# A change to a kernel

A Trainium2 kernel in raw Bass. Each change is traced through the code before it is run; then its result is given, and at the end why.

## The inputs

From the reference program:

~~~python
D_MODEL = 1024
BATCH = 1
SEQ = 1024
DEPTH = 1
HEAD_DIM = 64
MIX_WIDTH = D_MODEL
A_WIDTH = MIX_WIDTH // 2
A_Q_HEADS = A_WIDTH // HEAD_DIM
A_KV_HEADS = A_Q_HEADS // 4
A_GROUP = A_Q_HEADS // A_KV_HEADS
A_KV_WIDTH = A_KV_HEADS * HEAD_DIM
WINDOW = 128
BLOCK = 128
SPAN = BLOCK + 2 * WINDOW
B_WIDTH = MIX_WIDTH - A_WIDTH
B_HEADS = B_WIDTH // (2 * HEAD_DIM)
B_VDIM = 2 * HEAD_DIM
ROPE_THETA = 10000.0
EPS = 1e-6
SCALE = 1.0 / math.sqrt(HEAD_DIM)
NEG = -1e30
IN_SIZES = (A_WIDTH, A_KV_WIDTH, A_KV_WIDTH, A_WIDTH, B_WIDTH, B_WIDTH, B_WIDTH, B_WIDTH)
IN_WIDTH = sum(IN_SIZES)
IN_SPLITS = tuple(int(v) for v in np.cumsum(IN_SIZES)[:-1])
kernel_name = "hymba_swa_sink_diffattn_adaln_encoder"
_drawn_inputs = setup_inputs
def setup_inputs(seed: int = 0) -> dict:
    key = jax.random.key(seed)
    ks = jax.random.split(key, 20)
    f32 = jnp.float32
    nrm = lambda k, shape, s: jax.random.normal(k, shape, f32) * s
    L = DEPTH
    return {
        "x": nrm(ks[0], (BATCH, SEQ, D_MODEL), 1.0),
        "c": nrm(ks[1], (BATCH, D_MODEL), 1.0),
        "positions": (jnp.arange(SEQ, dtype=jnp.int32)[None, :]
                      + jax.random.randint(ks[2], (BATCH, 1), 0, 4096, dtype=jnp.int32)),
        "w_ada": nrm(ks[3], (L, D_MODEL, 3 * D_MODEL), D_MODEL ** -0.5),
        "b_ada": nrm(ks[4], (L, 3 * D_MODEL), 0.02),
        "norm_gain": 1.0 + nrm(ks[5], (L, D_MODEL), 0.05),
        "w_in": nrm(ks[6], (L, D_MODEL, IN_WIDTH), D_MODEL ** -0.5),
        "q_norm_a": 1.0 + nrm(ks[7], (L, HEAD_DIM), 0.05),
        "k_norm_a": 1.0 + nrm(ks[8], (L, HEAD_DIM), 0.05),
        "sink_a": nrm(ks[9], (L, A_Q_HEADS), 0.5),
        "q_norm_b": 1.0 + nrm(ks[10], (L, HEAD_DIM), 0.05),
        "k_norm_b": 1.0 + nrm(ks[11], (L, HEAD_DIM), 0.05),
        "lambda_q1": nrm(ks[12], (L, HEAD_DIM), 0.1),
        "lambda_k1": nrm(ks[13], (L, HEAD_DIM), 0.1),
        "lambda_q2": nrm(ks[14], (L, HEAD_DIM), 0.1),
        "lambda_k2": nrm(ks[15], (L, HEAD_DIM), 0.1),
        "subln_gain": 1.0 + nrm(ks[16], (L, B_VDIM), 0.05),
        "w_out": nrm(ks[17], (L, MIX_WIDTH, D_MODEL), MIX_WIDTH ** -0.5),
    }
def setup_inputs(seed=0):
    import zlib
    import numpy as np
    out = dict(_drawn_inputs(seed))
    spreads = {}
    factors = {'b_ada': 3.169,
     'norm_gain': 3.053,
     'q_norm_a': 8.0,
     'k_norm_a': 8.0,
     'sink_a': 8.0,
     'q_norm_b': 8.0,
     'k_norm_b': 8.0,
     'lambda_q1': 8.0,
     'lambda_k1': 6.333,
     'lambda_q2': 64.0,
     'lambda_k2': 8.0,
     'subln_gain': 3.91}
    for name, (base, spread) in spreads.items():
        noise = np.random.default_rng([zlib.crc32(name.encode()), seed]).standard_normal(out[name].shape)
        drawn = base * np.exp(spread * noise) if base else spread * noise
        out[name] = __import__('jax').numpy.asarray(drawn.astype(out[name].dtype))
    for name, factor in factors.items():
        out[name] = (out[name] * factor).astype(out[name].dtype)
    return out
~~~

## The kernel

This version passes the check below. Parts that the changes do not touch are left out, as marked.

~~~python
import numpy as np
from contextlib import ExitStack
import concourse.bass as bass
from concourse import mybir
F32 = mybir.dt.float32
F32R = mybir.dt.float32r
I32 = mybir.dt.int32
ACT = mybir.ActivationFunctionType
ALU = mybir.AluOpType
AXX = mybir.AxisListType.X
P = 128
S = 1024
D = 1024
HD = 64
NT = S // P
NK = D // P
CW = 512
HB = 4
HA = 8
GA = 2
NFULL = 6
NPROJ = (NFULL + 1) * NT
EPS = 1e-6
LAMBDA_INIT = 0.2
# ... lines 25 to 31 stand in the diff
        out[name] = (at, at + n)
        at += n
    return out, at
PARAMS, N_PARAMS = columns((("gain", 4 * HD), ("gain_swapped", 4 * HD), ("sink", HA), ("subln", 2 * HD),
# ... lines 36 to 39 left out
def two_pi_parts():
    rest, parts = 2 * np.pi, []
    for _ in range(3):
        step = 2.0 ** (np.floor(np.log2(rest)) - 8)
# ... lines 44 to 46 left out
def hymba_kernel(nc, x, w_ada, w_in, w_kv, w_out, params, positions, b_gate, consts, out, debug=None):
# ... lines 48 to 51 left out
    def sem(name):
        return mem.enter_context(nc.semaphore(name))
# ... lines 54 to 56 left out
    with mem:
        cst = sb("cst", [P, N_CONSTS])
        par = sb("par", [P, N_PARAMS])
        ident_r = sb("ident_r", [P, P], F32R)
        gate_row = sb("gate_row", [P, D])
        small = sb("small", [P, 128])
        kv_a = sb("kv_a", [P, NT, 4 * HD])
        q_a = sb("q_a", [P, NT, HA * HD])
        def const(name):
            return cst[:, CONSTS[name][0]:CONSTS[name][1]]
        def param(name):
            return par[:, PARAMS[name][0]:PARAMS[name][1]]
        first = [("qk_b", [P, 2, NT, CW], F32), ("v_b", [P, NT, CW], F32)]
# ... lines 70 to 76 left out
        (_, y_b, o_tb, prob, q1t, q2t, kt, q_st, k_st, v_hi, v_lo, at_hi, at_lo, bst) = phase_tensors([
            ("hold_qkv2", [P, 3, NT, CW], F32),
            ("y_b", [P, NT, CW], F32), ("o_tb", [P, 2, 2 * P], F32), ("prob", [P, 2, 2, S], F32),
            ("q1t", [P, 2, S], F32R), ("q2t", [P, 2, S], F32R), ("kt", [P, 2, S], F32R),
            ("q_st", [P, NT, 2, 3, HD], F32R), ("k_st", [P, NT, 2, 2, HD], F32R),
            ("v_hi", [P, NT, P], F32R), ("v_lo", [P, NT, P], F32R),
            ("at_hi", [P, NT, 2, 2 * P], F32R), ("at_lo", [P, NT, 2, 2 * P], F32R),
# ... lines 84 to 96 stand in the diff
            ("y_sq", [P, CW], F32), ("yt_hi", [P, 2, NK, P], F32R), ("yt_lo", [P, 2, NK, P], F32R),
            ("o_out", [P, 2, D], F32), ("cst3", [P, 4, NT, HB], F32)])
        ps = [mem.enter_context(nc.psum_tensor(f"ps{i}", [P, 2, 512], F32)) for i in range(4)]
        acc = [ps[i // 2][:, i % 2, :] for i in range(4)]
        silu_c, scale_a, shift_b = small[:, 0:8], small[:, 8:16], small[:, 16:24]
        x_ssq, x_ms, x_std, x_rstd = (small[:, 24 + 8 * i:32 + 8 * i] for i in range(4))
# ... lines 103 to 108 stand in the diff
               q_a[:, :, :].rearrange("p t c -> p (t c)").rearrange("p (k s) -> p k s", k=NK // 2)]
        x_in = kv_a[:, :, :].rearrange("p t c -> p (t c)").rearrange("p (s n) -> p s n", s=2)
# ... lines 111 to 132 left out
        gate_sum, gate_mm, gate_done, bg_in = sem("gate_sum"), sem("gate_mm"), sem("gate_done"), sem("bg_in")
        b_stage, b_v, b_v_free = sem("b_stage"), sem("b_v"), sem("b_v_free")
        b_first_hi, b_first_lo, b_scaled = sem("b_first_hi"), sem("b_first_lo"), sem("b_scaled")
        b_set, b_set_act, b_set_dve = sem("b_set"), sem("b_set_act"), sem("b_set_dve")
        b_qk, b_max, b_exp = sem("b_qk"), sem("b_max"), sem("b_exp")
        b_small, b_turn, b_hi, b_lo = sem("b_small"), sem("b_turn"), sem("b_hi"), sem("b_lo")
        b_attn = [sem(f"b_attn{i}") for i in range(2)]
        b_pv, b_ot, b_back, b_y = sem("b_pv"), sem("b_ot"), sem("b_back"), sem("b_y")
        a_kst, a_kset, a_kt_act, a_kt_dve = sem("a_kst"), sem("a_kset"), sem("a_kt_act"), sem("a_kt_dve")
        a_qst, a_vst, a_qset, a_qt_act, a_qt_dve = (sem("a_qst"), sem("a_vst"), sem("a_qset"),
                                                    sem("a_qt_act"), sem("a_qt_dve"))
# ... lines 144 to 149 stand in the diff
        c_in = [sem(f"c_in{i}") for i in range(3)]
        c_sq, c_ssq, c_std, c_rstd, c_norm, c_gain, c_cat = (sem("c_sq"), sem("c_ssq"), sem("c_std"), sem("c_rstd"),
# ... lines 152 to 154 left out
        carrier = {e: sem(f"wait_carrier_{e}") for e in ("pool", "dve")}
        stored = [sem(f"stored{i}") for i in range(2)]
# ... lines 157 to 162 stand in the diff
            engine.wait_ge(semaphore, value)
# ... lines 164 to 170 stand in the diff
                for s in range(STEP0, STEP0 + NT):
# ... lines 172 to 177 stand in the diff
            return qk_b[:, 1, :, bass.ds(h * P, P)].rearrange("p t (c d) -> p t c d", c=2)
        block = mem.enter_context(nc.Block())
        @block.sync
        def _(sp):
            sp.dma_start(par[:, :], params).then_inc(load, 16)
            sp.dma_start(cst[:, :], consts).then_inc(load, 16)
            sp.dma_start(pos_i, positions).then_inc(load, 16)
            for k in range(NK):
                if k >= 4:
                    sp.wait_ge(ada_sum, k - 3)
# ... lines 188 to 191 left out
                if k < 4:
                    sp.dma_start(w_raw[:, k, :], w_in[k, :, :]).then_inc(w_loaded[k], 16)
            with sp.Fori(0, NFULL - 1) as ci:
                for k in range(4, 4 + NK):
                    sp.wait_ge(w_ready, ci * NK + k - 3)
# ... lines 197 to 199 left out
            for k in range(4, NK):
                sp.wait_ge(w_ready, (NFULL - 1) * NK + k - 3)
                sp.dma_start(w_raw[:, k % 4, :], w_in[(NFULL - 1) * NK + k, :, :]).then_inc(w_loaded[k % 4], 16)
# ... lines 203 to 210 stand in the diff
                sp.dma_start(wo_raw[:, k % 2, :], w_out[k * P:(k + 1) * P, :]).then_inc(wo_in[k % 2], 16)
            sp.wait_ge(a_y, NT)
            sp.dma_start(o_out[:, 0, :], b_gate.broadcast_to([P, D])).then_inc(bg_in, 16)
            for t in range(NT + 3):
                if t >= 3:
                    sp.wait_ge(c_out, t - 2)
                    sp.dma_start(out[(t - 3) * P:(t - 2) * P, :], o_out[:, (t - 3) % 2, :]
                                 ).then_inc(stored[(t - 3) % 2], 16)
                if t < NT:
                    sp.dma_start(gates[:, t % 3, :], gates_dram[t * P:(t + 1) * P, :]).then_inc(c_in[t % 3], 16)
# ... lines 221 to 224 left out
        def _(pool):
# ... lines 226 to 239 left out
            def tables(g, m0):
# ... lines 241 to 243 left out
                for i, w in enumerate((gain, swap)):
                    for e in range(2):
                        dst = tab[:, i, :, :].rearrange("p t (e d) -> p t e d", e=2)[:, :, e, :]
                        pool.tensor_tensor(dst, cos_sin[:, i, :, :],
                                           w[:, :, e, :].broadcast_to([P, NT, HD // 2]),
                                           ALU.mult).then_inc(table_done, 1)
            def norm_chunk(ci, g, place, n_heads):
                tables(g, g * NT)
                wait_apart("pool", pool, table_done, 4 * g + 4)
                for t in range(NT):
                    wait_apart("pool", pool, bank_free[t % 4], 2 * ci + t // 4 + 1 + BANK0)
                    rope(place(t), n_heads, t, g * NT + t)
            for b in range(4):
                pool.sem_inc(bank_free[b], BANK0)
# ... lines 258 to 263 stand in the diff
                norm_chunk(ci, ci, lambda t: qk_b[:, bass.ds(ci, 1), t, :].rearrange("p o c -> p (o c)"), 8)
            pool.wait_ge(h_ready, 3)
# ... lines 266 to 277 left out
            def hi(dst, src, done):
                one = ones
                while len(one.shape) < len(src.shape):
                    one = one.unsqueeze(1)
                pool.tensor_tensor(dst, src, one.broadcast_to(list(src.shape)), ALU.mult).then_inc(done, 1)
            def lo(dst, src, high, done):
                pool.tensor_tensor(dst, src, high.bitcast(F32), ALU.subtract).then_inc(done, 1)
# ... lines 285 to 301 left out
            def combine(h, s):
                wait_apart("pool", pool, b_small, 2 * (NT * h + s) + 2)
                pool.tensor_tensor(prob[:, 0, 1, :], prob[:, 0, 1, :],
                                   bst[:, 6, s % NT:s % NT + 1].broadcast_to([P, S]), ALU.mult
                                   ).then_inc(b_scaled, 1)
                wait_apart("pool", pool, b_scaled, 4 * h + s // 2 + 1)
                pool.tensor_tensor(prob[:, 0, 0, :], prob[:, 0, 0, :], prob[:, 0, 1, :], ALU.add
                                   ).then_inc(b_attn[0], 1)
# ... lines 310 to 327 left out
            combine(0, 2)
            stage_high(1, 1)
            stage_low(1)
            combine(0, 4)
# ... lines 332 to 376 stand in the diff
                    pool.wait_ge(c_ssq, 2 * t - 1)
                yb = y_b[:, t, :]
                pool.tensor_tensor(y_sq[:, :], yb, yb, ALU.mult).then_inc(c_sq, 1)
# ... lines 380 to 409 left out
        def _(act):
# ... lines 411 to 419 left out
            for k in range(NK):
# ... lines 421 to 423 left out
                act.activation(sq[:, :, :].rearrange("p a c -> p (a c)"), x_in[:, k % 2, :], ACT.Square,
                               accum_out=x_ssq[:, k:k + 1]).then_inc(x_squared, 1)
# ... lines 426 to 437 left out
            for a, b in groups:
                for k in range(NK):
                    place = x_t[k // 4][:, k % 4, a * P:b * P]
# ... lines 441 to 509 left out
            def step(h, s, new):
                g = NT * h + s
                if s >= 2 and (new or s < NT + 2):
                    act.wait_ge(b_turn, g - 1)
                    act.activation(at_hi[:, :, (s - 2) // 2 % 2, (s % 2) * P:(s % 2 + 1) * P],
                                   ps[2][:, :, :].rearrange("p a (k s) -> p (a k) s", k=4), ACT.Copy
                                   ).then_inc(b_hi, 1)
                if not new:
                    o_copy(h, s, new)
                    return
                for c in range(2):
                    act.wait_ge(b_max, 2 * g + c + 1)
                    act.activation(prob[:, s % 2, c, :], ps[c][:, :, :].rearrange("p a c -> p (a c)"), ACT.Exp,
                                   bias=bst[:, c, s % NT:s % NT + 1],
                                   accum_out=bst[:, 2 + c, s % NT:s % NT + 1]).then_inc(b_exp, 1)
                if s == NT - 1 and not (isinstance(h, int) and h == HB - 1):
# ... lines 526 to 571 stand in the diff
            def y_hi(t):
                act.wait_ge(c_turn, t + 1)
                act.activation(yt_hi[:, t % 2, :, :].rearrange("p k s -> p (k s)"),
                               ps[2][:, :, :].rearrange("p a c -> p (a c)"), ACT.Copy).then_inc(c_hi, 1)
# ... lines 576 to 579 left out
        def _(dve):
# ... lines 581 to 586 left out
            def link(instruction):
                n_trig[0] += 1
                instruction.then_inc(trig_step, 1)
                dve.wait_ge(trig_step, n_trig[0])
# ... lines 591 to 636 left out
            for n, (a, b) in enumerate(groups):
# ... lines 638 to 641 left out
                for half in range(2):
                    dve.wait_ge(h_split, 2 * n + half + 1)
                    low = dve.tensor_tensor(h_lo[:, 4 * half:4 * half + 4, a * P:b * P],
# ... lines 645 to 677 left out
            for k in range(NK):
# ... lines 679 to 682 left out
                else:
                    dve.wait_ge(gate_sum, k)
                    dve.scalar_tensor_tensor(gate_row[:, :], gate_in[:, k % 4, :], silu_c[:, k:k + 1],
                                             gate_row[:, :], ALU.mult, ALU.add).then_inc(gate_sum, 1)
            lam = param("lambdas").rearrange("p (a b d) -> p a b d", a=2, b=2)
            link(dve.tensor_tensor(lam[:, :, 0, :], lam[:, :, 0, :], lam[:, :, 1, :], ALU.mult))
            dve.tensor_reduce(lam_sum, lam[:, :, 0, :], AXX, ALU.add).then_inc(setup_dve, 1)
# ... lines 690 to 692 left out
            with dve.Fori(3, 5) as ci:
                refill(ci, CW)
# ... lines 695 to 700 stand in the diff
                dve.tensor_tensor(st[:, :, :, 1, :], src, st[:, :, :, 0, :].bitcast(F32), ALU.subtract
                                  ).then_inc(b_first_lo, 1)
            def set_copy(h, n):
                dve.wait_ge(b_set, 6 * h + n + 1)
# ... lines 705 to 717 left out
            def step(h, s, new):
                g = NT * h + s
                j = s % NT
                if new:
                    for c in range(2):
                        dve.wait_ge(b_qk, 2 * g + c + 1)
                        dve.tensor_reduce(bst[:, c, j:j + 1], ps[c][:, :, :].rearrange("p a c -> p (a c)"), AXX,
                                          ALU.max, negate=True).then_inc(b_max, 1)
                if s >= 2 and (new or s < NT + 2):
                    dve.wait_ge(b_hi, g - 1)
                    place = slice((s % 2) * P, (s % 2 + 1) * P)
                    dve.tensor_tensor(at_lo[:, :, (s - 2) // 2 % 2, place],
                                      ps[2][:, :, :].rearrange("p a (k s) -> p (a k) s", k=4),
                                      at_hi[:, :, (s - 2) // 2 % 2, place].bitcast(F32), ALU.subtract
                                      ).then_inc(b_lo, 1)
                write_y(h, s)
                if not new:
                    return
                if s == NT - 1 and not (isinstance(h, int) and h == HB - 1):
                    for n in (1, 3, 5):
                        set_copy(h + 1, n)
                dve.wait_ge(b_exp, 2 * g + 2)
                dve.reciprocal(bst[:, 4:6, j:j + 1], bst[:, 2:4, j:j + 1]).then_inc(b_small, 1)
                dve.wait_ge(b_small, 2 * g + 1)
                dve.scalar_tensor_tensor(bst[:, 6, j:j + 1], bst[:, 2, j:j + 1], bst[:, 5, j:j + 1], neg_lam,
                                         ALU.mult, ALU.mult).then_inc(b_small, 1)
                if s % 2 == 1:
# ... lines 745 to 803 stand in the diff
            dve.tensor_tensor(gate_row[:, :], ps[3][:, :, :].rearrange("p a c -> p (a c)"),
                              o_out[:, 0, :], ALU.add).then_inc(gate_done, 1)
            def statistics(t):
                dve.wait_ge(c_sq, t + 1)
                dve.tensor_reduce(cst3[:, 0, t, :], heads(y_sq[:, :], HB), AXX, ALU.add).then_inc(c_ssq, 1)
                dve.wait_ge(c_ssq, 2 * t + 1)
                dve.tensor_scalar(cst3[:, 1, t, :], cst3[:, 0, t, :], 1.0 / (2 * HD), EPS, ALU.mult, ALU.add
                                  ).then_inc(c_ssq, 1)
                dve.wait_ge(c_std, t + 1)
                dve.reciprocal(cst3[:, 3, t, :], cst3[:, 2, t, :]).then_inc(c_rstd, 1)
# ... lines 814 to 838 left out
        def _(pe):
            ident = const("identity")
# ... lines 841 to 915 left out
            def pv(h, m, half):
# ... lines 917 to 920 left out
                pe.wait_ge(b_v, 4 * (h + m // 4) + 2 * half + 2)
# ... lines 922 to 926 left out
                if half == 1:
                    last.then_inc(b_pv, 1)
                elif m == 3:
# ... lines 930 to 936 stand in the diff
                last.then_inc(b_back, 1)
            def step(h, s, new):
                change = s == NT - 1
                more = new and not (isinstance(h, int) and h == HB - 1 and change)
                head, j = (h + 1, s + 1 - NT) if s + 1 >= NT else (h, s + 1)
                if more and not change:
                    scores(head, j, 0)
                if more and change:
                    sets(head, (0, 1))
                if s >= 1 and (new or s < NT + 1):
                    turn(h, s - 1)
                if more and change:
                    sets(head, (2, 3, 4, 5))
                    scores(head, 0, 0)
                    scores(head, 0, 1)
                if more and not change:
                    scores(head, j, 1)
                if s >= 6 and s % 2 == 0:
                    back(h, (s - 6) // 2)
                if s >= 3 and (new or s < NT + 3):
                    pv(h, (s - 3) // 2, (s - 3) % 2)
# ... lines 958 to 1041 stand in the diff
            last.then_inc(gate_mm, 1)
            def turn_y(t):
                pe.wait_ge(c_cat, 2 * t + 2)
                if t >= 1:
# ... lines 1046 to 1051 left out
            pe.wait_ge(a_y, NT)
            turn_y(0)
            for t in range(NT):
                pe.wait_ge(c_lo, t + 1)
                if t >= 2:
                    pe.wait_ge(c_scaled, t - 1)
                for half in range(2):
                    o = ps[t % 2][:, half, :]
                    w = slice(half * 512, (half + 1) * 512)
                    for k in range(NK):
                        pe.matmul(o, yt_hi[:, t % 2, k, :], wo_hi[:, k, w], start=(k == 0), stop=False)
                        pe.matmul(o, yt_hi[:, t % 2, k, :], wo_lo[:, k, w], start=False, stop=False)
                        last = pe.matmul(o, yt_lo[:, t % 2, k, :], wo_hi[:, k, w], start=False, stop=(k == NK - 1))
# ... lines 1065 to 1068 left out
def constants():
# ... lines 1070 to 1076 left out
    band = np.zeros((P, 3 * P), np.float32)
# ... lines 1078 to 1081 left out
    scale = np.repeat(np.float32([HD ** -0.5, 1.0, HD ** -0.5, 1.0]), HD)
# ... lines 1083 to 1118 left out
~~~

## The check

Each version is built for the chip and then run in the instruction-level simulator with its race detector on. The run must end, and the outputs must be finite and agree with the reference within bounds. A version can fail by a data race, a semaphore race, a deadlock, NaN or inf, wrong values, a read of memory that it has not written, or a refusal by the build. The simulator fills memory that was never written with NaN and refuses most reads of bytes that still belong to an earlier tile. The race detector takes semaphore waits and drains, with what follows from them, as order. Queue order serves between TensorE's matmuls and transposes, except in the row-tile case below; on another engine it does not order a compute instruction's write after an earlier compute instruction's read, whatever the distance. It also counts as data races, when nothing orders them, two engines on one PSUM bank and 32-partition quadrant, reads included; two matmuls from different row tiles of one tiling mode into one bank and quadrant; and two Pool instructions in which different Q7 cores both read or both write the same 16 partitions, the cores being counted from each operand's start partition. A wait on an engine's compute instruction covers its earlier compute instructions. Most reads of SBUF or PSUM bytes last written under another tensor's name are refused, padding included.

## Change 1, to the kernel above

~~~diff
--- before.py
+++ after.py
@@ -25,7 +25,7 @@
 ROPE_THETA = 10000.0
 MAGIC = 1.5 * 2.0 ** 23
 PI_IN = 3.1415925
-MASKED = -1e30
+MASKED = -2.0 ** 100
 def columns(parts):
     at, out = 0, {}
     for name, n in parts:
@@ -84,13 +84,13 @@
             ("bst", [P, 8, NT], F32)])
         lower = [("wo_hi", [P, NK, D], F32R), ("ka_st", [P, NT, GA, 2, HD], F32R), ("wo_raw", [P, 2, D], F32),
                  ("hold_yb", [P, NT, CW], F32), ("wo_lo", [P, NK, D], F32R)]
-        (wo_hi, ka_st, wo_raw, _, wo_lo, kta, qa_st, qa1, qa2, va_st, masked, prob_a, pt_hi, pt_lo, o_ta,
+        (wo_hi, ka_st, wo_raw, _, wo_lo, prob_a, o_ta, qa_st, va_st, mask, kta, qa1, qa2, pt_hi, pt_lo,
          ast) = phase_tensors(lower + [
-            ("kta", [P, GA, S], F32R), ("qa_st", [P, HA, 3, HD], F32R),
-            ("qa1", [P, HA, P], F32R), ("qa2", [P, HA, P], F32R), ("va_st", [P, 3, GA, 2, HD], F32R),
-            ("masked", [P, 2, 3 * P], F32), ("prob_a", [P, 4, 3 * P], F32),
+            ("prob_a", [P, 4, 3 * P], F32), ("o_ta", [P, GA, 4 * P], F32),
+            ("qa_st", [P, HA, 3, HD], F32R), ("va_st", [P, 3, GA, 2, HD], F32R), ("mask", [P, 3 * P], F32R),
+            ("kta", [P, GA, S], F32R), ("qa1", [P, 2, HA, P], F32R), ("qa2", [P, 2, HA, P], F32R),
             ("pt_hi", [P, GA, 3, 4 * P], F32R), ("pt_lo", [P, GA, 3, 4 * P], F32R),
-            ("o_ta", [P, GA, 4 * P], F32), ("ast", [P, 8, HA], F32)])
+            ("ast", [P, 2, 8, HA], F32)])
         (_, _, _, _, _, x_res, gates, y_cat, y_sq, yt_hi, yt_lo, o_out, cst3) = phase_tensors(
             [(n + "_", s, d) for n, s, d in lower] + [
             ("x_res", [P, 3, D], F32), ("gates", [P, 3, D], F32), ("y_cat", [P, 2, D], F32),
@@ -103,6 +103,7 @@
         ones, neg_lam = small[:, 56:57], small[:, 57:58]
         lam_sum, lam_exp = small[:, 58:60], small[:, 60:62]
         pos_f = small[:, 72:80]
+        neg_sink = small[:, 88:96]
         pos_i = small[:, 64:72].bitcast(I32)
         ada = qk_b[:, :, :, :].rearrange("p a t c -> p (a t c)").rearrange("p (s n) -> p s n", s=4)
         x_t = [v_b[:, :, :].rearrange("p t c -> p (t c)").rearrange("p (k s) -> p k s", k=NK // 2),
@@ -144,6 +145,7 @@
         a_qk, a_max, a_neg, a_exp, a_turn, a_hi, a_lo = (sem("a_qk"), sem("a_max"), sem("a_neg"), sem("a_exp"),
                                                          sem("a_turn"), sem("a_hi"), sem("a_lo"))
         a_pv, a_ot, a_back, a_y = sem("a_pv"), sem("a_ot"), sem("a_back"), sem("a_y")
+        a_mask = sem("a_mask")
         a_sink, a_sink_exp, a_den = sem("a_sink"), sem("a_sink_exp"), sem("a_den")
         wo_in = [sem(f"wo_in{i}") for i in range(2)]
         wo_split = sem("wo_split")
@@ -157,6 +159,7 @@
         groups = ((0, 1), (1, 4), (4, 8))
         ROPE0 = 2
         BANK0 = 1
+        Y0 = 1
         def heads(ap, n):
             return ap.rearrange("p (h d) -> p h d", h=n)
         def wait_apart(name, engine, semaphore, value):
@@ -164,7 +167,7 @@
             if not isinstance(value, int):
                 engine.sem_inc(carrier[name], 1)
         STEP0 = 6
-        def steps(engine, step):
+        def steps(engine, step, after_exponentials):
             for s in range(STEP0):
                 step(0, s, True)
             with engine.Fori(0, HB - 1) as h:
@@ -172,6 +175,26 @@
                     step(h, s, True)
             for s in range(STEP0, STEP0 + NT):
                 step(HB - 1, s, s < NT)
+                if s == NT:
+                    after_exponentials()
+        def tile_steps(engine, step):
+            def both(i0):
+                for parity in range(2):
+                    for s in range(4):
+                        step(i0 + parity, parity, s)
+            both(0)
+            with engine.Fori(1, NT // 2 - 1) as half:
+                both(half * 2)
+            both(NT - 2)
+            for s in range(4):
+                step(NT, 0, s)
+            step(NT + 1, 1, 0)
+        def exists(i):
+            return not isinstance(i, int) or 0 <= i < NT
+        def n_keys(i):
+            return 2 if isinstance(i, int) and i in (0, NT - 1) else 3
+        def pair_before(i, s):
+            return (i, s - 1) if s else (i - 1, 3)
         def head_q(h):
             return qk_b[:, 0, :, bass.ds(h * P, P)].rearrange("p t (c d) -> p t c d", c=2)
         def head_k(h):
@@ -203,8 +226,7 @@
             for k in range(NK):
                 sp.wait_ge(w_ready, NFULL * NK + k - 3)
                 sp.dma_start(w_raw[:, k % 4, 0:4 * HD], w_kv[k, :, :]).then_inc(w_loaded[k % 4], 16)
-            sp.wait_ge(b_lo, HB * NT)
-            sp.wait_ge(b_back, HB * 4)
+            sp.wait_ge(b_v, 4 * HB)
             for k in range(NK):
                 if k >= 2:
                     sp.wait_ge(wo_split, 2 * (k - 1))
@@ -258,6 +280,7 @@
             for b in range(2):
                 pool.sem_inc(gate_stored[b], 16)
             pool.sem_inc(rope_done, ROPE0)
+            pool.sem_inc(b_y, Y0)
             pool.wait_ge(setup_act, 3)
             pool.wait_ge(setup_dve, 3)
             with pool.Fori(0, 2) as ci:
@@ -332,45 +355,51 @@
             with pool.Fori(0, HB - 2) as h:
                 between(h, True)
             between(HB - 2, False)
-            combine(HB - 1, 6)
-            pool.wait_ge(b_lo, HB * NT)
-            pool.wait_ge(b_back, HB * 4)
-            pool.wait_ge(b_y, HB * 4)
             ka = kv_a[:, :, 0:2 * HD].rearrange("p t (g d) -> p t g d", g=GA)
             for g in range(GA):
                 hi(ka_st[:, :, g, 0, :], ka[:, :, g, :], a_kst)
             pool.wait_ge(a_kst, 2)
             for g in range(GA):
                 lo(ka_st[:, :, g, 1, :], ka[:, :, g, :], ka_st[:, :, g, 0, :], a_kst)
-            def stage_a(i, k0, nk, wait):
-                if wait:
-                    wait_apart("pool", pool, a_qset, 2 * i)
-                q = heads(q_a[:, bass.ds(i, 1), :].rearrange("p o c -> p (o c)"), HA)
+            combine(HB - 1, 6)
+            def stage_qa(i):
+                if i >= 1:
+                    pool.wait_ge(a_qset, 4 * i)
+                else:
+                    pool.wait_ge(b_set, 6 * HB)
+                q = heads(q_a[:, i, :], HA)
                 hi(qa_st[:, :, 0, :], q, a_qst)
                 hi(qa_st[:, :, 2, :], q, a_qst)
-                wait_apart("pool", pool, a_qst, 3 * i + 1)
+                pool.wait_ge(a_qst, 3 * i + 1)
                 lo(qa_st[:, :, 1, :], q, qa_st[:, :, 0, :], a_qst)
-                if wait:
-                    wait_apart("pool", pool, a_pv, 2 * i)
-                for g in range(GA):
-                    v = kv_a[:, bass.ds(k0, nk), 2 * HD + g * HD:2 * HD + (g + 1) * HD]
-                    hi(va_st[:, 0:nk, g, 0, :], v, a_vst)
-                    wait_apart("pool", pool, a_vst, 4 * i + 2 * g + 1)
-                    lo(va_st[:, 0:nk, g, 1, :], v, va_st[:, 0:nk, g, 0, :], a_vst)
+            def stage_va(i, g):
+                if i >= 1:
+                    pool.wait_ge(a_pv, 2 * i - 1 + g)
+                k0 = max(i - 1, 0)
+                v = kv_a[:, k0:k0 + n_keys(i), 2 * HD + g * HD:2 * HD + (g + 1) * HD]
+                hi(va_st[:, 0:n_keys(i), g, 0, :], v, a_vst)
+                pool.wait_ge(a_vst, 4 * i + 2 * g + 1)
+                lo(va_st[:, 0:n_keys(i), g, 1, :], v, va_st[:, 0:n_keys(i), g, 0, :], a_vst)
             def split_wo(k):
                 pool.wait_ge(wo_in[k % 2], 16 * (k // 2 + 1))
                 hi(wo_hi[:, k, :], wo_raw[:, k % 2, :], wo_split)
                 pool.wait_ge(wo_split, 2 * k + 1)
                 lo(wo_lo[:, k, :], wo_raw[:, k % 2, :], wo_hi[:, k, :], wo_split)
-            stage_a(0, 0, 2, False)
-            stage_a(1, 0, 3, True)
-            for k in range(2):
-                split_wo(k)
-            for i in range(2, NT - 1):
-                stage_a(i, i - 1, 3, True)
+            stage_qa(0)
+            pool.tensor_tensor(mask[:, :], const("band"), ones.broadcast_to([P, 3 * P]), ALU.mult).then_inc(a_mask, 1)
+            stage_va(0, 0)
+            stage_va(0, 1)
+            stage_qa(1)
+            pool.wait_ge(b_lo, HB * NT)
+            pool.wait_ge(b_back, HB * 4)
+            pool.wait_ge(b_y, HB * 4 + Y0)
+            split_wo(0)
+            for i in range(1, NT):
+                if i + 1 < NT:
+                    stage_qa(i + 1)
+                stage_va(i, 0)
+                stage_va(i, 1)
                 split_wo(i)
-            stage_a(NT - 1, NT - 2, 2, True)
-            split_wo(NT - 1)
             pool.wait_ge(a_y, NT)
             def squares(t):
                 if t >= 1:
@@ -526,46 +555,42 @@
                     for n in (0, 2, 4):
                         set_copy(h + 1, n)
                 o_copy(h, s, new)
-            steps(act, step)
-            act.wait_ge(a_kset, 1)
-            act.activation(kta[:, 0, :], ps[0][:, :, :].rearrange("p a c -> p (a c)"), ACT.Copy).then_inc(a_kt_act, 1)
-            def q_copy(i):
-                act.wait_ge(a_qset, 2 * i + 1)
-                act.activation(qa1[:, :, :].rearrange("p h s -> p (h s)"),
-                               ps[3][:, :, :].rearrange("p a c -> p (a c)"), ACT.Copy).then_inc(a_qt_act, 1)
-            def pa_hi(i, hh, nk):
-                act.wait_ge(a_turn, HA * i + hh + 1)
-                act.activation(pt_hi[:, hh // 4, 0:nk, (hh % 4) * P:(hh % 4 + 1) * P],
-                               ps[1][:, hh % 2, 0:nk * P].rearrange("p (k s) -> p k s", k=nk), ACT.Copy
-                               ).then_inc(a_hi, 1)
-            def oa_copy(i, g):
-                act.wait_ge(a_pv, 2 * i + g + 1)
-                act.activation(o_ta[:, g, :], ps[2][:, 0, :], ACT.Copy).then_inc(a_ot, 1)
-            def tile_a(i, nk, first, last):
-                for hh in range(HA):
-                    act.wait_ge(a_neg, HA * i + hh + 1)
-                    if hh >= 4:
-                        act.wait_ge(a_turn, HA * i + hh - 3)
-                    act.activation(prob_a[:, hh % 4, 0:nk * P], masked[:, hh % 2, 0:nk * P], ACT.Exp,
-                                   bias=ast[:, 1, hh:hh + 1], accum_out=ast[:, 2, hh:hh + 1]).then_inc(a_exp, 1)
-                    if hh >= 1:
-                        pa_hi(i, hh - 1, nk)
-                    if hh == 1 and not first:
-                        oa_copy(i - 1, 1)
-                    if hh == 7:
-                        oa_copy(i, 0)
-                pa_hi(i, HA - 1, nk)
-                act.wait_ge(a_sink, i + 1)
-                act.activation(ast[:, 4, :], ast[:, 3, :], ACT.Exp).then_inc(a_sink_exp, 1)
-                if not last:
-                    q_copy(i + 1)
-                else:
-                    oa_copy(i, 1)
-            q_copy(0)
-            tile_a(0, 2, True, False)
-            with act.Fori(1, NT - 1) as i:
-                tile_a(i, 3, False, False)
-            tile_a(NT - 1, 2, False, True)
+            def keys_a():
+                act.wait_ge(a_kset, 1)
+                act.activation(kta[:, 0, :], ps[0][:, :, :].rearrange("p a c -> p (a c)"), ACT.Copy
+                               ).then_inc(a_kt_act, 1)
+            steps(act, step, keys_a)
+            def q_copy(i, parity, half):
+                act.wait_ge(a_qset, 4 * i + 2 * half + 1)
+                act.activation(qa1[:, parity, 4 * half:4 * half + 4, :].rearrange("p h s -> p (h s)"),
+                               ps[3][:, 1, :], ACT.Copy).then_inc(a_qt_act, 1)
+            def step_a(i, parity, s):
+                n = 4 * i + s
+                bi, bs = pair_before(i, s)
+                if exists(bi):
+                    nk = n_keys(bi)
+                    act.wait_ge(a_turn, n)
+                    act.activation(pt_hi[:, bs // 2, 0:nk, (bs % 2) * 2 * P:(bs % 2 + 1) * 2 * P].rearrange(
+                        "p k (h s) -> p h k s", h=2), ps[2][:, :, 0:nk * P].rearrange("p h (k s) -> p h k s", k=nk),
+                        ACT.Copy).then_inc(a_hi, 1)
+                if exists(i):
+                    nk = n_keys(i)
+                    act.wait_ge(a_neg, n + 1)
+                    for hh in range(2):
+                        act.activation(prob_a[:, 2 * (s % 2) + hh, 0:nk * P], ps[s % 2][:, hh, 0:nk * P], ACT.Exp,
+                                       bias=ast[:, parity, 1, 2 * s + hh:2 * s + hh + 1],
+                                       accum_out=ast[:, parity, 2, 2 * s + hh:2 * s + hh + 1]).then_inc(a_exp, 1)
+                if s % 2 == 0 and exists(i - 1):
+                    act.wait_ge(a_pv, 2 * i - 1 + s // 2)
+                    act.activation(o_ta[:, s // 2, :], ps[3][:, 0, :], ACT.Copy).then_inc(a_ot, 1)
+                if s % 2 == 0 and exists(i) and exists(i + 1):
+                    q_copy(i + 1, 1 - parity, s // 2)
+                if s == 3 and exists(i):
+                    act.wait_ge(a_sink, i + 1)
+                    act.activation(ast[:, parity, 4, :], ast[:, parity, 3, :], ACT.Exp).then_inc(a_sink_exp, 1)
+            q_copy(0, 0, 0)
+            q_copy(0, 0, 1)
+            tile_steps(act, step_a)
             def root(t):
                 act.wait_ge(c_ssq, 2 * t + 2)
                 act.activation(cst3[:, 2, t, :], cst3[:, 1, t, :], ACT.Sqrt).then_inc(c_std, 1)
@@ -695,6 +720,7 @@
             norm_chunk(5, 2 * NT, lambda t: q_a[:, t, :], CW, 4 * HD)
             norm_chunk(6, 3 * NT, lambda t: kv_a[:, t, 0:2 * HD], 2 * HD, 0)
             dve.wait_ge(setup_act, 4)
+            link(dve.tensor_scalar(neg_sink, param("sink"), -1.0, None, ALU.mult))
             link(dve.tensor_scalar(neg_lam, lam_exp[:, 1:2], lam_exp[:, 0:1], -LAMBDA_INIT, ALU.subtract, ALU.add))
             for n, (st, src) in enumerate(((q_st, head_q(0)), (k_st, head_k(0)))):
                 dve.wait_ge(b_first_hi, n + 1)
@@ -745,59 +771,57 @@
                     dve.wait_ge(b_small, 2 * g + 2)
                     dve.scalar_tensor_tensor(prob[:, 1, 0, :], prob[:, 1, 1, :], bst[:, 6, j:j + 1],
                                              prob[:, 1, 0, :], ALU.mult, ALU.add).then_inc(b_attn[1], 1)
-            steps(dve, step)
-            dve.wait_ge(a_kset, 2)
-            dve.tensor_copy(kta[:, 1, :], ps[1][:, :, :].rearrange("p a c -> p (a c)")).then_inc(a_kt_dve, 1)
-            def q_copy(i):
-                dve.wait_ge(a_qset, 2 * i + 2)
-                dve.tensor_copy(qa2[:, :, :].rearrange("p h s -> p (h s)"),
-                                ps[3][:, :, :].rearrange("p a c -> p (a c)")).then_inc(a_qt_dve, 1)
-            def pa_lo(i, hh, nk):
-                dve.wait_ge(a_hi, HA * i + hh + 1)
-                place = slice((hh % 4) * P, (hh % 4 + 1) * P)
-                dve.tensor_tensor(pt_lo[:, hh // 4, 0:nk, place],
-                                  ps[1][:, hh % 2, 0:nk * P].rearrange("p (k s) -> p k s", k=nk),
-                                  pt_hi[:, hh // 4, 0:nk, place].bitcast(F32), ALU.subtract).then_inc(a_lo, 1)
-            def write_ya(i):
-                dve.wait_ge(a_back, 2 * i + 2)
-                dve.tensor_tensor(q_a[:, bass.ds(i, 1), :].rearrange("p o (h d) -> p (o h) d", h=HA),
-                                  heads(ps[2][:, 1, :], HA),
-                                  ast[:, 6, :].unsqueeze(2).broadcast_to([P, HA, HD]), ALU.mult).then_inc(a_y, 1)
-            def tile_a(i, nk, first, last):
-                off = P if first else 0
-                for hh in range(HA):
-                    wait_apart("dve", dve, a_qk, HA * i + hh + 1)
-                    if hh >= 2:
-                        wait_apart("dve", dve, a_exp, HA * i + hh - 1)
-                    dve.tensor_tensor_reduce(out=masked[:, hh % 2, 0:nk * P], in0=ps[0][:, hh % 2, 0:nk * P],
-                                             in1=const("band")[:, off:off + nk * P], scale=1.0,
-                                             scalar=param("sink")[:, hh:hh + 1], op0=ALU.add, op1=ALU.max,
-                                             accum_out=ast[:, 0, hh:hh + 1]).then_inc(a_max, 1)
-                    dve.wait_ge(a_max, HA * i + hh + 1)
-                    dve.tensor_scalar(ast[:, 1, hh:hh + 1], ast[:, 0, hh:hh + 1], -1.0, None, ALU.mult
+            def keys_a():
+                dve.wait_ge(a_kset, 2)
+                dve.tensor_copy(kta[:, 1, :], ps[1][:, :, :].rearrange("p a c -> p (a c)")).then_inc(a_kt_dve, 1)
+            steps(dve, step, keys_a)
+            def q_copy(i, parity, half):
+                dve.wait_ge(a_qset, 4 * i + 2 * half + 2)
+                dve.tensor_copy(qa2[:, parity, 4 * half:4 * half + 4, :].rearrange("p h s -> p (h s)"),
+                                ps[3][:, 1, :]).then_inc(a_qt_dve, 1)
+            def step_a(i, parity, s):
+                n = 4 * i + s
+                bi, bs = pair_before(i, s)
+                if exists(i):
+                    nk = n_keys(i)
+                    pair = slice(2 * s, 2 * s + 2)
+                    dve.wait_ge(a_qk, n + 1)
+                    dve.tensor_reduce(ast[:, parity, 0, pair], ps[s % 2][:, :, 0:nk * P], AXX, ALU.max, negate=True
+                                      ).then_inc(a_max, 1)
+                    dve.wait_ge(a_max, n + 1)
+                    dve.tensor_tensor(ast[:, parity, 1, pair], ast[:, parity, 0, pair], neg_sink[:, pair], ALU.min
                                       ).then_inc(a_neg, 1)
-                    if hh >= 2:
-                        pa_lo(i, hh - 2, nk)
-                    if hh == 4 and not first:
-                        write_ya(i - 1)
-                dve.wait_ge(a_neg, HA * i + HA)
-                dve.tensor_tensor(ast[:, 3, :], ast[:, 1, :], param("sink"), ALU.add).then_inc(a_sink, 1)
-                pa_lo(i, 6, nk)
-                pa_lo(i, 7, nk)
-                dve.wait_ge(a_sink_exp, i + 1)
-                dve.tensor_tensor(ast[:, 5, :], ast[:, 4, :], ast[:, 2, :], ALU.add).then_inc(a_den, 1)
-                dve.wait_ge(a_den, 2 * i + 1)
-                dve.reciprocal(ast[:, 6, :], ast[:, 5, :]).then_inc(a_den, 1)
-                if not last:
-                    q_copy(i + 1)
-                else:
-                    dve.wait_ge(a_den, 2 * i + 2)
-                    write_ya(i)
-            q_copy(0)
-            tile_a(0, 2, True, False)
-            with dve.Fori(1, NT - 1) as i:
-                tile_a(i, 3, False, False)
-            tile_a(NT - 1, 2, False, True)
+                if s == 3 and exists(i):
+                    dve.wait_ge(a_neg, n + 1)
+                    dve.tensor_tensor(ast[:, parity, 3, :], ast[:, parity, 1, :], param("sink"), ALU.add
+                                      ).then_inc(a_sink, 1)
+                if s == 0 and exists(i - 2):
+                    dve.wait_ge(a_back, i - 1)
+                    dve.wait_ge(a_den, 2 * i - 2)
+                    dve.tensor_tensor(heads(q_a[:, bass.ds(i - 2, 1), :].rearrange("p o c -> p (o c)"), HA),
+                                      heads(ps[3][:, 1, :], HA),
+                                      ast[:, parity, 6, :].unsqueeze(2).broadcast_to([P, HA, HD]), ALU.mult
+                                      ).then_inc(a_y, 1)
+                if exists(bi):
+                    nk = n_keys(bi)
+                    place = pt_hi[:, bs // 2, 0:nk, (bs % 2) * 2 * P:(bs % 2 + 1) * 2 * P]
+                    low = pt_lo[:, bs // 2, 0:nk, (bs % 2) * 2 * P:(bs % 2 + 1) * 2 * P]
+                    dve.wait_ge(a_hi, n)
+                    dve.tensor_tensor(low.rearrange("p k (h s) -> p h k s", h=2),
+                                      ps[2][:, :, 0:nk * P].rearrange("p h (k s) -> p h k s", k=nk),
+                                      place.rearrange("p k (h s) -> p h k s", h=2).bitcast(F32), ALU.subtract
+                                      ).then_inc(a_lo, 1)
+                if s == 0 and exists(i - 1):
+                    dve.wait_ge(a_sink_exp, i)
+                    dve.tensor_tensor(ast[:, 1 - parity, 5, :], ast[:, 1 - parity, 4, :], ast[:, 1 - parity, 2, :],
+                                      ALU.add).then_inc(a_den, 1)
+                    dve.wait_ge(a_den, 2 * i - 1)
+                    dve.reciprocal(ast[:, 1 - parity, 6, :], ast[:, 1 - parity, 5, :]).then_inc(a_den, 1)
+                if s in (1, 2) and exists(i) and exists(i + 1):
+                    q_copy(i + 1, 1 - parity, s - 1)
+            q_copy(0, 0, 0)
+            q_copy(0, 0, 1)
+            tile_steps(dve, step_a)
             dve.wait_ge(gate_mm, 1)
             dve.wait_ge(bg_in, 16)
             dve.wait_ge(a_den, 2 * NT)
@@ -930,7 +954,7 @@
                     last.then_inc(b_v_free, 1)
             def back(h, m):
                 pe.wait_ge(b_ot, 4 * h + m + 1)
-                pe.wait_ge(b_y, 4 * h + m)
+                pe.wait_ge(b_y, 4 * h + m + Y0)
                 for t in range(2):
                     last = pe.transpose(ps[3][:, 1, (2 * (m % 2) + t) * P:(2 * (m % 2) + t + 1) * P],
                                         o_tb[:, m % 2, t * P:(t + 1) * P], ident)
@@ -958,84 +982,105 @@
             sets(0, range(6))
             scores(0, 0, 0)
             scores(0, 0, 1)
-            steps(pe, step)
-            pe.wait_ge(a_kst, 4)
-            for g in range(GA):
-                for t in range(NT):
-                    last = pe.transpose(ps[g][:, t // 4, (t % 4) * P:(t % 4 + 1) * P].bitcast(F32R),
-                                        ka_st[:, t, g, :, :].rearrange("p a d -> p (a d)"), ident_r[:, :])
-                last.then_inc(a_kset, 1)
-            def q_sets(i):
-                pe.wait_ge(a_qst, 3 * i + 3)
-                for n in range(2):
-                    if n == 1:
-                        pe.wait_ge(a_qt_act, i + 1)
-                    for hh in range(HA):
-                        last = pe.transpose(ps[3][:, hh // 4, (hh % 4) * P:(hh % 4 + 1) * P].bitcast(F32R),
-                                            qa_st[:, hh, n:n + 2, :].rearrange("p a d -> p (a d)"), ident_r[:, :])
-                    last.then_inc(a_qset, 1)
-            def scores_a(i, hh, k0, nk, wait):
-                if wait:
-                    pe.wait_ge(a_max, HA * i + hh - 1)
-                elif hh == 0:
-                    pe.wait_ge(a_qt_dve, i + 1)
-                keys = kta[:, hh // 4, bass.ds(k0 * P, nk * P)]
-                pe.matmul(ps[0][:, hh % 2, 0:nk * P], qa1[:, hh, :], keys, start=True, stop=False)
-                pe.matmul(ps[0][:, hh % 2, 0:nk * P], qa2[:, hh, :], keys, start=False, stop=True
-                          ).then_inc(a_qk, 1)
-            def turn_a(i, hh, nk):
-                pe.wait_ge(a_exp, HA * i + hh + 1)
-                if hh >= 2:
-                    pe.wait_ge(a_lo, HA * i + hh - 1)
-                for k in range(nk):
-                    last = pe.transpose(ps[1][:, hh % 2, k * P:(k + 1) * P], prob_a[:, hh % 4, k * P:(k + 1) * P],
-                                        ident)
+            def keys_a():
+                pe.wait_ge(a_kst, 4)
+                pe.wait_ge(b_exp, 2 * NT * HB)
+                for g in range(GA):
+                    for t in range(NT):
+                        last = pe.transpose(ps[g][:, t // 4, (t % 4) * P:(t % 4 + 1) * P].bitcast(F32R),
+                                            ka_st[:, t, g, :, :].rearrange("p a d -> p (a d)"), ident_r[:, :])
+                    last.then_inc(a_kset, 1)
+            steps(pe, step, keys_a)
+            def q_unit(i, u):
+                if u == 0:
+                    pe.wait_ge(a_qst, 3 * i + 3)
+                    if isinstance(i, int) and i < 3:
+                        pe.wait_ge(b_y, 4 * HB + Y0)
+                    else:
+                        pe.wait_ge(a_y, i - 2)
+                elif u % 2 == 1:
+                    pe.wait_ge(a_qt_act, 2 * i + u // 2 + 1)
+                else:
+                    pe.wait_ge(a_qt_dve, 2 * i + u // 2)
+                for hh in range(4):
+                    last = pe.transpose(ps[3][:, 1, hh * P:(hh + 1) * P].bitcast(F32R),
+                                        qa_st[:, 4 * (u // 2) + hh, u % 2:u % 2 + 2, :].rearrange("p a d -> p (a d)"),
+                                        ident_r[:, :])
+                last.then_inc(a_qset, 1)
+            def scores_a(i, parity, s):
+                if s % 2 == 0:
+                    pe.wait_ge(a_qt_act, 2 * i + s // 2 + 1)
+                    pe.wait_ge(a_qt_dve, 2 * i + s // 2 + 1)
+                if not (isinstance(i, int) and i == 0 and s < 2):
+                    pe.wait_ge(a_exp, 2 * (4 * i + s) - 2)
+                nk = n_keys(i)
+                first = isinstance(i, int) and i == 0
+                for hh in range(2):
+                    o = ps[s % 2][:, hh, 0:nk * P]
+                    keys = kta[:, s // 2, bass.ds(0 if first else (i - 1) * P, nk * P)]
+                    pe.matmul(o, qa1[:, parity, 2 * s + hh, :], keys, start=True, stop=False)
+                    pe.matmul(o, qa2[:, parity, 2 * s + hh, :], keys, start=False, stop=False)
+                    last = pe.matmul(o, ident_r[:, :], mask[:, P if first else 0:(P if first else 0) + nk * P],
+                                     start=False, stop=True)
+                last.then_inc(a_qk, 1)
+            def turn_a(i, s):
+                n = 4 * i + s
+                pe.wait_ge(a_exp, 2 * n + 2)
+                if not (isinstance(i, int) and n == 0):
+                    pe.wait_ge(a_lo, n)
+                for hh in range(2):
+                    for k in range(n_keys(i)):
+                        last = pe.transpose(ps[2][:, hh, k * P:(k + 1) * P],
+                                            prob_a[:, 2 * (s % 2) + hh, k * P:(k + 1) * P], ident)
                 last.then_inc(a_turn, 1)
-            def pv_a(i, g, nk, first):
-                pe.wait_ge(a_lo, HA * i + 4 * g + 4)
-                pe.wait_ge(a_vst, 4 * i + 4)
-                if not (first and g == 0):
+            def pv_a(i, g):
+                pe.wait_ge(a_lo, 4 * i + 2 * g + 2)
+                pe.wait_ge(a_vst, 4 * i + 2 * g + 2)
+                if not (isinstance(i, int) and i == 0 and g == 0):
                     pe.wait_ge(a_ot, 2 * i + g)
+                nk = n_keys(i)
                 for k in range(nk):
                     v = va_st[:, k, g, :, :].rearrange("p a d -> p (a d)")
-                    pe.matmul(ps[2][:, 0, :], v, pt_hi[:, g, k, :], start=(k == 0), stop=False)
-                    last = pe.matmul(ps[2][:, 0, :], v, pt_lo[:, g, k, :], start=False, stop=(k == nk - 1))
+                    pe.matmul(ps[3][:, 0, :], v, pt_hi[:, g, k, :], start=(k == 0), stop=False)
+                    last = pe.matmul(ps[3][:, 0, :], v, pt_lo[:, g, k, :], start=False, stop=(k == nk - 1))
                 last.then_inc(a_pv, 1)
-            def back_a(i, first):
-                for g in range(GA):
-                    pe.wait_ge(a_ot, 2 * i + g + 1)
-                    for n in range(4):
-                        last = pe.matmul(ps[2][:, 1, (4 * g + n) * HD:(4 * g + n + 1) * HD],
-                                         o_ta[:, g, n * P:(n + 1) * P], const("halves"), start=True, stop=True)
-                    last.then_inc(a_back, 1)
-            def tile_a(i, k0, nk, nk1, first, last):
-                for hh in range(HA):
-                    if hh + 2 < HA:
-                        scores_a(i, hh + 2, k0, nk, True)
-                    turn_a(i, hh, nk)
-                    if hh == 2 and not first:
-                        back_a(i - 1, first)
-                    if hh == 5:
-                        pv_a(i, 0, nk, first)
-                if not last:
-                    q_sets(i + 1)
-                    k1 = 0 if first else k0 + 1
-                    pe.wait_ge(a_max, HA * i + HA)
-                    scores_a(i + 1, 0, k1, nk1, False)
-                    scores_a(i + 1, 1, k1, nk1, False)
-                pv_a(i, 1, nk, first)
-                if last:
-                    back_a(i, first)
-            q_sets(0)
+            def back_a(i):
+                pe.wait_ge(a_ot, 2 * i + 2)
+                if exists(i + 2):
+                    pe.wait_ge(a_qt_dve, 2 * i + 6)
+                elif i == NT - 1:
+                    pe.wait_ge(a_y, NT - 1)
+                for n in range(2 * 4):
+                    last = pe.matmul(ps[3][:, 1, n * HD:(n + 1) * HD],
+                                     o_ta[:, n // 4, (n % 4) * P:(n % 4 + 1) * P], const("halves"),
+                                     start=True, stop=True)
+                last.then_inc(a_back, 1)
+            def step_a(i, parity, s):
+                bi, bs = pair_before(i, s)
+                more = exists(i) and exists(i + 1)
+                if exists(bi):
+                    turn_a(bi, bs)
+                if s == 2 and more:
+                    q_unit(i + 1, 2)
+                if s < 3 and exists(i):
+                    scores_a(i, parity, s + 1)
+                elif s == 3 and more:
+                    scores_a(i + 1, 1 - parity, 0)
+                if s == 3 and exists(i):
+                    pv_a(i, 0)
+                if s == 1 and exists(i - 1):
+                    pv_a(i - 1, 1)
+                if s == 3 and exists(i - 1):
+                    back_a(i - 1)
+                if s < 3 and more:
+                    q_unit(i + 1, (0, 1, 3)[s])
+            for u in range(4):
+                q_unit(0, u)
             pe.wait_ge(a_kt_act, 1)
             pe.wait_ge(a_kt_dve, 1)
-            scores_a(0, 0, 0, 2, False)
-            scores_a(0, 1, 0, 2, False)
-            tile_a(0, 0, 2, 3, True, False)
-            with pe.Fori(1, NT - 2) as i:
-                tile_a(i, i - 1, 3, 3, False, False)
-            tile_a(NT - 2, NT - 3, 3, 2, False, False)
-            tile_a(NT - 1, NT - 2, 2, 0, False, True)
+            pe.wait_ge(a_mask, 1)
+            scores_a(0, 0, 0)
+            tile_steps(pe, step_a)
             for half in range(2):
                 last = pe.matmul(ps[3][:, half, :], const("ones"), gate_row[:, half * 512:(half + 1) * 512],
                                  start=True, stop=True)
~~~

### Trace

1. The hunks in diff order.
- `MASKED` becomes -2^100.
- The phase-A tensors are reordered. `qa1`/`qa2` and `ast` gain a parity, and `mask` is new.
- `neg_sink` takes `small[:, 88:96]`; `a_mask` and `Y0` are added.
- `steps` gains a callback at s == NT. `tile_steps`, `exists`, `n_keys` and `pair_before` are new.
- SP waits on `b_v` 16 before loading `wo_raw`.
- Pool increments `b_y` by 1, stages `ka_st` and `qa_st` early, builds `mask`, and splits `wo` once per tile.
- ACT, DVE and PE phase A now works in pairs of heads. Scores go to `ps[0]`/`ps[1]`, turned probabilities to `ps[2]`, PV to `ps[3][:, 0]`, and both q transposes and `back_a` to `ps[3][:, 1]`.

2. Mask value. The mask is added by `pe.matmul(o, ident_r[:, :], mask[...])`. Off-diagonal products are 0 times a finite power of two, so they are 0. A masked score becomes about -2^100, and exp gives 0. `mask` is written by Pool, and PE waits `a_mask` 1 before the first score. The operands are in SBUF, and the output is at most 384 fp32, inside one bank. Closed.

3. Overlay offsets, counted from the end of the 65536 bytes held by `hold_qkv2` and `y_b`.
- Old: `o_tb` 0, `prob` 2048, `q1t` 18432, `q2t` 26624, `kt` 34816, `q_st` 43008, `k_st` 55296, `v_hi` 63488, `v_lo` 67584, `at_hi` 71680, `at_lo` 88064, `bst` 104448.
- New: `wo_lo` 0, `prob_a` 32768, `o_ta` 38912, `qa_st` 43008, `va_st` 49152, `mask` 52224, `kta` 53760, `qa1` 61952, `qa2` 70144, `pt_hi` 78336, `pt_lo` 90624, `ast` 102912 to 103424.
- The new end lies below the old phase's 104704, so space closes.

4. Is early staging safe? `qa_st`, `va_st` and `mask` end at 53760, inside `q_st`. `pool.wait_ge(b_set, 6 * HB)` means PE has made its last read of `q_st`. `kta` covers the `q_st` tail and part of `k_st`. Its writers wait `a_kset`, which PE raises after all sets. `qa1`, `qa2`, `pt_hi`, `pt_lo`, `prob_a` and `ast` are first written after PE work that follows `steps`. `wo_lo` waits for `b_lo`, `b_back` and `b_y` 17. `ka_st` lies on v_b tiles 0 to 3. Pool's reads of those are in omitted lines, but the own-semaphore wait inside `combine` would cover earlier Pool work. No fault is printed here.

5. Does the callback deadlock? At head 3, s = 8, PE waits `a_kst` 4 and `b_exp` 64. Pool stages `ka_st` before `combine(HB - 1, 6)`, with waits only on itself. ACT's last exponentials come at s = 7, whose scores PE issued at s = 6. Afterwards phase B uses only `ps[2]` and `ps[3]`, while the keys use `ps[0]` and `ps[1]`. Closed.

6. Can `b_y`'s offset be met by another increment? `back(0, 0)` waits for 1. DVE's first increment follows `b_back`, which follows that wait, so only Pool's can meet it. `back(0, 1)` needs 2, which takes both. Closed.

7. Score banks. `scores_a` for pair n waits `a_exp` 2n - 2, the exponentials through pair n - 2, which used the same `ps[n % 2]`. DVE's maximum precedes them through `a_neg`. `turn_a` for pair n waits `a_lo` n, so `ps[2]` is free. Closed.

8. Tile 0's q units in `ps[3][:, 1]`. Unit 0 waits `a_qst` 3 and `b_y` 17. Unit 1 waits `a_qt_act` 1, unit 2 waits `a_qt_dve` 1, and unit 3 waits `a_qt_act` 2. After unit 3, `a_qset` is 4 and DVE runs `q_copy(0, 0, 1)`: `dve.wait_ge(a_qset, 4 * i + 2 * half + 2)` = 4. It then reads `ps[3][:, 1, :]` and raises `a_qt_dve` to 2.

9. Which PE write comes next in that bank, and does it wait for `a_qt_dve` 2? PE passes `a_kt_act` 1, `a_kt_dve` 1 and `a_mask` 1. `scores_a(0, 0, 0)` waits `a_qt_act` 1 and `a_qt_dve` 1. `step_a(0, 0, 0)` has no pair before it. It issues `scores_a(0, 0, 1)`, where s = 1 is odd and the `a_exp` wait is skipped by `i == 0 and s < 2`. Then comes `q_unit(1, 0)`: `pe.wait_ge(a_qst, 3 * i + 3)` = 6 and, since i < 3, `b_y` 17. It transposes into `ps[3][:, 1, ...]`.

10. Could one of these waits imply the copy by a chain? `a_qst` 6 comes from Pool's `stage_qa(1)`, which waits `a_qset` 4, a PE increment. Before it Pool does `stage_qa(0)`, the mask and `stage_va(0, ·)`, none of which waits on anything DVE does after its copy. `b_y` 17 and `a_kt_dve` 1 are both earlier on DVE than the copy, and `a_qt_dve` 1 is the half-0 copy. So DVE's read and PE's write of the same bank and quadrants have no order. The Trainium skill's PSUM page says a TensorE write and a VectorE read on one bank and quadrant are not arbitrated and need a semaphore guard.

11. Is the same place covered later? For `q_unit(2, 0)` in step (1, 0), `turn_a(0, 3)` comes first and waits `a_lo` 3. DVE raises that in step (0, 3), after `q_copy(1, ·, 1)` in step (0, 2). Middle tiles close the same way, and `a_y` i - 2 covers the read of y. Only the handover from tile 0 to tile 1 lacks cover.

12. Remaining handovers. `back_a(i)` in step (i + 1, 3) waits `a_ot` 2i + 2 and `a_qt_dve` 2i + 6, the tile i + 2 copies, the last of them made in step (i + 1, 2). For tile 6 `exists(8)` is false, and for tile 7 it waits `a_y` 7. `stage_va(i, g)` waits `a_pv` 2i - 1 + g, the previous use of that group's slot. `stage_qa(i + 1)` waits on units PE finished in step (i - 1, 2). No cycle appears, so the run reaches `q_unit(1, 0)`.

13. Weighing. The unordered pair of step 10 is present on every schedule, since no semaphore path exists. In time Pool's staging of tile 1 probably lets the DVE copy finish, so values would likely stay right, but the detector goes by order. It is met at the start of phase A. The forecast is a data race on `ps[3][:, 1]` between DVE's `q_copy(0, 0, 1)` and PE's `q_unit(1, 0)`.

Verdict before the run: it fails with a data race (chance of passing: 6 in 100).

### Result

The version failed with a data race.

~~~text
PsumBankConflict: PSUM bank conflict (core 0): PE WRITE(ps3) and the earlier DVE READ(ps3) both use PSUM bank 7, partitions 0-31, and nothing orders them: the earlier instruction is DVE instruction #484 and engine PE is only synchronized with DVE instructions through #483.
Prior Instruction I-3055 : DVE TensorCopy wait:S[a_qset]>=4 out=[dt.float32r@qa2_set+512:[[2048, 128], [1, 512]]] in=[dt.float32@ps3_set+512:[[1024, 128], [1, 512]]]  update:S[a_qt_dve]++1
Current Instruction I-4850 :  PE Matmult wait:S[b_y]>=17 out=[dt.float32r@ps3_set+512:[[1024, 128], [1, 128]]] in=[dt.float32r@ident_r_set:[[128, 128], [1, 128]], dt.float32r@qa_st_set:[[1536, 128], [1, 128]]] start_tensor_calc=True stop_tensor_calc=True is_transpose=True tile_size=(128, 128) tile_position=(0, 0) 
  Fi
~~~

## Trying a fix

Step 10 found this: DVE #484, released at `a_qset` 4, reads bank 7 while PE's `b_y` 17 Matmult, `q_unit(1, 0)`, knows DVE only through #483. PE needs `a_qt_dve` 2. Likewise the gate matmuls overwrite `ps[3][:, 1]` without `a_y` 8; both places need waits.

~~~diff
--- before.py
+++ after.py
@@ -997,4 +997,6 @@
                     if isinstance(i, int) and i < 3:
                         pe.wait_ge(b_y, 4 * HB + Y0)
+                        if i >= 1:
+                            pe.wait_ge(a_qt_dve, 2 * i)
                     else:
                         pe.wait_ge(a_y, i - 2)
@@ -1082,4 +1084,5 @@
             scores_a(0, 0, 0)
             tile_steps(pe, step_a)
+            pe.wait_ge(a_y, NT)
             for half in range(2):
                 last = pe.matmul(ps[3][:, half, :], const("ones"), gate_row[:, half * 512:(half + 1) * 512],
~~~

`a_qt_dve` 2 is raised by the very copy that reads bank 7, and that copy needs only `a_qset` 4, already raised, so no cycle arises. The last y product needs `a_back` 8, raised before the added `a_y` 8 wait, and DVE waits `gate_mm` only afterwards. Slots for `o_ta`, `ast` and the probabilities recount cleanly. The remaining risk is an overlay or a count resting on left-out lines, or a numerical bound not yet reached. Chance of passing: 82 in 100.

The patched version passed the check.

The run confirms that the patched version passes with both waits, though it was not run on a chip. No run tested the `a_y` hunk alone, so that part rests on the printed order. The patch cures the fault and keeps the change. It gives up overlap: `q_unit(1, 0)` now follows DVE's copy, and the gate matmuls follow the last y product. `a_qt_dve` 4 for tile 2 adds no order, as step 11 shows.

## Why change 1 failed

Queue order on PE says nothing about a reader on DVE, so PE's next write to the same bank and quadrants needs a wait whose chain contains DVE's last read there. The rule comes from the check and the PSUM page that step 10 cites. Before the change `q_copy` read all of `ps[3]` once per tile, and `scores_a` at `hh == 0` waited `a_qt_dve` i + 1 before the next `q_sets`. The change split the copy in halves, and tile 0's second half lost that cover.

The same rule applies after the loop. The old y product lay in `ps[2][:, 1]`, so the gate matmuls into `ps[3]` met no read of y; the change moved y into their bank.

A chip has no guard either: by the PSUM page, overlap raises `PSUM_COLLISION` and can corrupt the read, and an early write would also replace tile 0's q data. Pool's staging work probably lets the copy finish first; the timing was not run.

The trace in hindsight. Steps 8 to 10 decided it; the message confirms their pair, bank and wait values.

Step 11 is false in "Only the handover from tile 0 to tile 1 lacks cover". A second one was open. After `back_a(7)` in step (8, 3), PE's gate matmuls wrote `ps[3][:, half, :]` with no wait, while DVE reads tile 7's y from `ps[3][:, 1, :]` in step (9, 0) after `a_back` 8. Step 12 passed over it. It comes later than the reported race, and the failing run did not reach it; the patched version orders it with `a_y` 8.

Step 4 (Pool's reads of `v_b`) and step 6 (DVE's `b_y` increment) leaned on left-out lines. The patched version ran to its end with both unchanged.

To carry over. When one PSUM bank takes on several uses in turn, list every access to it, including the first handover and the code after the loop, and name what orders it after the last access by another engine to the same 32-partition quadrants; a wait on a third engine counts only if its chain contains that access.
